# A change to a kernel

A Trainium2 kernel in raw Bass. Each change is traced through the code before it is run; then its result is given, and at the end why.

## The inputs

From the reference program:

~~~python
D_MODEL = 1024
BATCH = 1
SEQ = 256
DEPTH = 2
CHUNK = 64
Q_BLOCK = 128
RMS_EPS = 1e-6
ROPE_THETA = 10000.0
NEG_INF = -1e30
A_HEADS = 16
A_KV_HEADS = 2
A_GROUP = A_HEADS // A_KV_HEADS
A_HEAD_DIM = 64
A_WINDOW = 128
A_WIN_CHUNKS = A_WINDOW // CHUNK
B_HEADS = 8
B_Q_LORA = 384
B_KV_LORA = 256
B_NOPE = 64
B_ROPE = 32
B_V = 64
B_QK = B_NOPE + B_ROPE
D_FF = 4 * D_MODEL
IN_SPLITS = (A_HEADS * A_HEAD_DIM, A_KV_HEADS * A_HEAD_DIM, A_KV_HEADS * A_HEAD_DIM,
             B_Q_LORA, B_KV_LORA + B_ROPE, D_MODEL, D_MODEL)
IN_COLS = sum(IN_SPLITS)
IN_OFFSETS = tuple(int(v) for v in np.cumsum(IN_SPLITS)[:-1])
kernel_name = "hybrid_swa_sink_mla_gated_encoder"
_drawn_inputs = setup_inputs
def setup_inputs(seed: int = 0) -> dict:
    key = jax.random.key(seed)
    ks = jax.random.split(key, 24)
    def w(k, shape, fan_in):
        return jax.random.normal(k, shape, jnp.float32) * fan_in ** -0.5
    def gain(k, n):
        return 1.0 + 0.05 * jax.random.normal(k, (DEPTH, n), jnp.float32)
    x = jax.random.normal(ks[0], (BATCH, SEQ, D_MODEL), jnp.float32)
    positions = jnp.broadcast_to(jnp.arange(SEQ, dtype=jnp.int32)[None, :], (BATCH, SEQ))
    return {
        "x": x,
        "positions": positions,
        "g_mix_pre": gain(ks[1], D_MODEL),
        "g_mix_post": gain(ks[2], D_MODEL),
        "g_mlp_pre": gain(ks[3], D_MODEL),
        "g_mlp_post": gain(ks[4], D_MODEL),
        "w_in": w(ks[5], (DEPTH, D_MODEL, IN_COLS), D_MODEL),
        "b_gate": 0.1 * jax.random.normal(ks[6], (DEPTH, 2, D_MODEL), jnp.float32),
        "sinks": 0.5 * jax.random.normal(ks[7], (DEPTH, A_HEADS), jnp.float32),
        "q_norm": gain(ks[8], B_Q_LORA),
        "kv_norm": gain(ks[9], B_KV_LORA),
        "w_uq": w(ks[10], (DEPTH, B_Q_LORA, B_HEADS * B_QK), B_Q_LORA),
        "w_ukv": w(ks[11], (DEPTH, B_KV_LORA, B_HEADS * (B_NOPE + B_V)), B_KV_LORA),
        "w_oa": w(ks[12], (DEPTH, A_HEADS * A_HEAD_DIM, D_MODEL), A_HEADS * A_HEAD_DIM),
        "w_ob": w(ks[13], (DEPTH, B_HEADS * B_V, D_MODEL), B_HEADS * B_V),
        "w_out": w(ks[14], (DEPTH, D_MODEL, D_MODEL), D_MODEL),
        "w_mlp_in": w(ks[15], (DEPTH, D_MODEL, D_FF), D_MODEL),
        "w_mlp_out": w(ks[16], (DEPTH, D_FF, D_MODEL), D_FF),
    }
def setup_inputs(seed=0):
    import zlib
    import numpy as np
    out = dict(_drawn_inputs(seed))
    spreads = {}
    factors = {'sinks': 8.0}
    for name, (base, spread) in spreads.items():
        noise = np.random.default_rng([zlib.crc32(name.encode()), seed]).standard_normal(out[name].shape)
        drawn = base * np.exp(spread * noise) if base else spread * noise
        out[name] = __import__('jax').numpy.asarray(drawn.astype(out[name].dtype))
    for name, factor in factors.items():
        out[name] = (out[name] * factor).astype(out[name].dtype)
    return out
~~~

## The kernel

This version passes the check below. Parts that the changes do not touch are left out, as marked.

~~~python
from contextlib import ExitStack
import concourse.bass as bass
import numpy as np
from concourse import mybir
F32 = mybir.dt.float32
F32R = mybir.dt.float32r
I32 = mybir.dt.int32
BF16 = mybir.dt.bfloat16
ALU = mybir.AluOpType
ACT = mybir.ActivationFunctionType
AX = mybir.AxisListType.X
P = 128
D = 1024
SEQ = 256
DEPTH = 2
CHUNK = 64
TT = SEQ // P
KD = D // P
# ... lines 19 to 21 left out
AH, AKV, AD = 16, 2, 64
AG = AH // AKV
BH, BQL, BKL, BN, BR, BV = 8, 384, 256, 64, 32, 64
BQK = BN + BR
DFF = 4 * D
COL = 512
# ... lines 28 to 31 left out
SCALE_A = AD ** -0.5
SCALE_B = BQK ** -0.5
NCHUNK = SEQ // CHUNK
BK = BQK + NCHUNK
NPAIR = AG // 2
NGAIN = KD + KD + KQ + KV
G_PRE, G_MLP, G_QN, G_KVN = 0, KD, 2 * KD, 2 * KD + KQ
GAINS = ((G_PRE, KD), (G_MLP, KD), (G_QN, KQ), (G_KVN, KV))
LOADS = (
# ... lines 41 to 44 left out
NL = len(LOADS)
NP = 2 * NL
RAW = 4
RING = 4
# ... lines 49 to 53 left out
def transfers(n):
    upto = sum(KQ if LOADS[m][0] in ("uqp", "uqn") else 1 for m in range(n % RAW, n + 1, RAW))
    return upto, sum(KQ if LOADS[m][0] in ("uqp", "uqn") else 1 for m in range(n % RAW, NL, RAW))
def piece_rows(p):
# ... lines 58 to 80 stand in the diff
    out += [("xm", t, h) for t in range(TT) for h in range(2)]
    out += [("h", t) for t in range(TT)]
    return out
FILLS = fill_order()
NF = len(FILLS)
FILL = {name: i for i, name in enumerate(FILLS)}
# ... lines 87 to 93 left out
SUMS = {n: i for i, n in enumerate((s, t) for s in ("x", "cq", "ckv", "mixpost", "xm", "mlppost") for t in range(TT))}
NSUM = len(SUMS)
SUM_PARTS = [(n, h) for n in SUMS for h in range(2 if n[0] in ("mixpost", "mlppost") else 1)]
NPART = len(SUM_PARTS)
WIDTH = {"x": D, "cq": BQL, "ckv": BKL, "mixpost": D, "xm": D, "mlppost": D}
# ... lines 99 to 101 left out
    def count(self, per_layer, n, per_j=0):
        value = self.l * per_layer + n
        return value if self.j is None else value + self.j * per_j
class Steps:
    def __init__(self, eng, sem, per_layer=0, per_j=0):
        self.eng, self.sem, self.per_layer, self.per_j, self.n, self.pos = eng, sem, per_layer, per_j, 0, None
    def link(self, instruction):
        instruction.then_inc(self.sem, 1)
        self.n += 1
        self.eng.wait_ge(self.sem, self.n if self.pos is None else self.pos.count(self.per_layer, self.n, self.per_j))
def build(nc, x_d, pos_d, g_mix_pre, g_mix_post, g_mlp_pre, g_mlp_post, w_in, b_gate, sinks_d, q_norm,
          kv_norm, w_uq, w_ukv, w_oa, w_ob, w_out, w_mlp_in, w_mlp_out, out_d):
    ctx = ExitStack()
    with ctx:
        def sb(name, shape, dt=F32):
            return ctx.enter_context(nc.sbuf_tensor(name, shape, dt))
        def sem(name):
            return ctx.enter_context(nc.semaphore(name))
        raw = sb("raw", [P, RAW, 4 * COL])
        w_hi = sb("w_hi", [P, RING, 2 * COL], F32R)
        w_lo = sb("w_lo", [P, RING, 2 * COL], F32R)
        s1_both = sb("s1_both", [P, 2, KD, SEQ], F32R)
        s1_hi, s1_lo = s1_both[:, 0], s1_both[:, 1]
        s2_hi = sb("s2_hi", [P, KD, SEQ], F32R)
        s2_lo = sb("s2_lo", [P, KD, SEQ], F32R)
# ... lines 127 to 129 left out
        tok = sb("tok", [P, TT, D])
        gate_a = sb("gate_a", [P, TT, D])
        gate_b = sb("gate_b", [P, TT, D])
# ... lines 133 to 144 stand in the diff
        probsT = sb("probsT", [P, 4, COL])
        neg_m = sb("neg_m", [P, TT * (AH + BH)])
        row_max = sb("row_max", [P, TT * (AH + BH)])
        row_sum = sb("row_sum", [P, TT * (AH + BH)])
        sink_e = sb("sink_e", [P, TT * AH])
        denom = sb("denom", [P, TT * (AH + BH)])
        neg_sink = sb("neg_sink", [P, AKV * NPAIR])
        sink_in = sb("sink_in", [P, AH])
# ... lines 153 to 157 left out
        rstd = sb("rstd", [P, NSUM])
# ... lines 159 to 166 left out
        pos_f = sb("pos_f", [P, TT])
        freq = sb("freq", [P, AD // 2])
# ... lines 169 to 174 stand in the diff
        raw_full = [sem(f"raw_full{i}") for i in range(RAW)]
        hi_ready = sem("hi_ready")
        lo_ready = sem("lo_ready")
        piece_used = sem("piece_used")
        tile0_done = sem("tile0_done")
        tp_full = sem("tp_full")
# ... lines 181 to 184 left out
        sums_ready = sem("sums_ready")
        rstd_ready = sem("rstd_ready")
# ... lines 187 to 193 stand in the diff
        scores_ready = sem("scores_ready")
        neg_max = sem("neg_max")
        sink_arg = sem("sink_arg")
        sink_exp = sem("sink_exp")
        probs_ready = sem("probs_ready")
        denom_ready = sem("denom_ready")
        denom_inverse = sem("denom_inverse")
        probs_scaled = sem("probs_scaled")
        y_hi = sem("y_hi")
        pv_done = sem("pv_done")
# ... lines 204 to 232 left out
        angles = sem("angles")
        sines = sem("sines")
# ... lines 235 to 248 left out
        def split_view(buf, p):
            k0, k1 = piece_rows(p)
            return buf[:, p % RING, 0:(k1 - k0) * LOADS[p // 2][2]]
        def stationary(name):
            kind = name[0]
            if kind in ("x", "xm"):
                _, t, h = name
                return s1_hi, s1_lo, 4 * h, 4, t
            if kind == "cq":
                return s2_hi, s2_lo, 0, KQ, name[1]
# ... lines 259 to 265 stand in the diff
            if kind == "h":
                return s2_hi, s2_lo, 0, 4, name[1]
        def bank(name):
            return tp[FILL[name] % 2]
        def bank_done(name):
            return tp_done[FILL[name] % 2]
        def bank_turn(pos, name):
            return pos.count(NF // 2, 1 + FILL[name] // 2 + 1)
        def bank_of_h(buf, b):
            return buf[:, b, 0:COL].rearrange("p (k n) -> p k n", k=2)
        h_banks = sc + tp
# ... lines 277 to 287 stand in the diff
            n = 2 * heads * half
# ... lines 289 to 382 left out
        def _(pool):
# ... lines 384 to 431 left out
            def sink_terms(pos, i):
                kind, t, gr, h, n = QUANTA[i]
                c = q_col(i)
                pool.wait_ge(probs_ready, pos.count(NQ, i + 1))
                pool.wait_ge(sink_exp, pos.count(NA, i + 1))
# ... lines 437 to 448 stand in the diff
                steps.per_layer = 31
                steps.pos, steps.n, first = pos, origin, origin
# ... lines 451 to 459 left out
                for name, c0, N in (("cq", 0, BQL), ("ckv", BQL, BKL)):
                    for t in range(TT):
                        to_rstd(pos, (name, t))
                    for t in range(TT):
                        c = SUMS[(name, t)]
                        pool.wait_ge(rstd_ready, pos.count(NSUM, c + 1))
                        rows = latent[:, t, c0:c0 + N]
                        g.tensor_tensor(rows, rows, rstd[:, c:c + 1].to_broadcast([P, N]), ALU.mult).then_inc(latent_scaled, 1)
                if l == 0:
                    pool.wait_ge(rstd_ready, 3 * TT)
# ... lines 470 to 486 stand in the diff
                    kp = latent[:, t, BQL + BKL:BQL + BKL + BR]
                    pool_rope(kp.rearrange("p (h c d) -> p h c d", h=1, c=2), 1, BR // 2, t, 2).then_inc(pool_roped, 1)
                    pool.wait_ge(pool_roped, pos.count(6, 2 * POOL_ROPED["kpe"] + t + 1))
                for t in range(TT):
                    pool.wait_ge(proj_out, pos.count(10, 2 * PROJ["uqp"] + t + 1))
                    qb = gate_b[:, t, 0:BH * BR].rearrange("p (h c d) -> p h c d", h=BH, c=2)
                    pool_rope(qb, BH, BR // 2, t, 2).then_inc(pool_roped, 1)
# ... lines 494 to 519 left out
        def _(act):
# ... lines 521 to 532 left out
            def hi(pos, upto):
                while state[0] <= upto:
                    p = state[0]
                    n = p // 2
                    if pos.l == 0 and pos.j is None and p == 0:
                        act.wait_ge(first_loaded, 16)
                    elif p % 2 == 0 or p == 1:
                        loads, in_layer = transfers(n)
                        act.wait_ge(raw_full[n % RAW], pos.count(16 * in_layer, 16 * loads, 16))
                    act.wait_ge(piece_used, pos.count(NP, p + 1, 8))
                    src, high = in_order(p, raw_view(p), split_view(w_hi, p))
                    s.copy(high, src).then_inc(hi_ready, 1)
                    state[0] += 1
            def turned_hi(pos, name):
# ... lines 547 to 560 left out
                if col is None:
                    s.activation(dst, src, ACT.Copy, scale=0.5 if kind == "mix" else 1.0).then_inc(tp_hi, 1)
                    return
                for k in range(nk):
                    ins = s.activation(dst[:, k, :], src[:, k, :], ACT.Copy, scale=gain[:, col + k:col + k + 1])
                ins.then_inc(tp_hi, 1)
# ... lines 567 to 579 stand in the diff
                    for i in range(4):
                        ins = s.copy(qT_b[BN:BQK, i::4, :], b[i * BR:(i + 1) * BR, :].rearrange("p (h n) -> p h n", h=2))
                ins.then_inc(bank_done(name), 1)
# ... lines 583 to 606 left out
            def used(pos, p, per_j=8):
                act.wait_ge(piece_used, pos.count(NP, RING + p + 1, per_j))
# ... lines 609 to 626 left out
            def h_hi_of(pos, j, k0, p):
                if p is not None:
                    used(pos, p)
                for b in range(2):
                    act.wait_ge(h_ready, pos.count(TT * MJ, TT * j + b + 1, TT))
# ... lines 632 to 644 stand in the diff
            state = [0]
            for l in range(DEPTH):
# ... lines 647 to 670 left out
                for t in range(TT):
# ... lines 672 to 680 left out
                    s.activation(k_a[:, t, :, 0:AD], acc[t][:, 0:AKV * AD].rearrange("p (g d) -> p g d", g=AKV), ACT.Copy,
                                 scale=rs(("x", t))).then_inc(proj_out, 1)
                act.wait_ge(rest_now, 1)
# ... lines 684 to 690 stand in the diff
                for t in range(TT):
                    s.copy(gate_b[:, t, 0:BH * BR], sc[0][:, t * BH * BR:(t + 1) * BH * BR]).then_inc(proj_out, 1)
                hi(pos, 22)
                used(pos, 19)
                for u in range(2):
                    nope_copy(qT_b, 4 * u, acc[u])
# ... lines 697 to 702 stand in the diff
                for c, p in ((0, 25), (1, 27)):
                    hi(pos, p + 3 - c)
                    used(pos, p)
                    nope_copy(kT_b, 4 * c, acc[2 * c])
                    for t in range(TT):
# ... lines 708 to 721 stand in the diff
                            hi(pos, P_STEP + 3 + 2 * r)
# ... lines 723 to 791 left out
        def _(dve):
# ... lines 793 to 831 left out
            def lo(pos, upto):
                while state[0] <= upto:
                    p = state[0]
                    dve.wait_ge(hi_ready, pos.count(NP, p + 1, 8))
                    src, high, low = in_order(p, raw_view(p), split_view(w_hi, p).bitcast(F32), split_view(w_lo, p))
                    v.tensor_tensor(low, src, high, ALU.subtract).then_inc(lo_ready, 1)
                    state[0] += 1
# ... lines 839 to 873 left out
            def sum_h(pos, j, p, banks=h_banks):
                dve.wait_ge(piece_used, pos.count(NP, RING + p + 1, 8))
                for b in range(2):
                    dve.wait_ge(h_ready, pos.count(TT * MJ, TT * (j - 1) + b + 1, TT))
                    for f in range(2):
                        bank = banks[2 * b + f]
# ... lines 880 to 882 left out
            def turned_copy(pos, name):
                dve.wait_ge(tp_full, pos.count(NF, FILL[name] + 1))
# ... lines 885 to 902 stand in the diff
                n = QUANTA[i][4]
                c = q_col(i)
                if i < NA:
                    dve.wait_ge(denom_ready, pos.count(NA, i + 1))
                else:
                    dve.wait_ge(probs_ready, pos.count(NQ, i + 1))
                v.reciprocal(denom[:, c:c + n], (denom if i < NA else row_sum)[:, c:c + n]).then_inc(denom_inverse, 1)
# ... lines 910 to 914 left out
            def used(pos, p):
                dve.wait_ge(piece_used, pos.count(NP, RING + p + 1))
# ... lines 917 to 919 left out
            def wait_rstd(pos, name):
# ... lines 921 to 943 stand in the diff
                    dve.wait_ge(pool_roped, pos.count(6, 6))
# ... lines 945 to 962 left out
            def update_x(pos, name, which, between=None, before=None):
# ... lines 964 to 978 left out
                for c in range(2):
                    cols = slice(c * COL, (c + 1) * COL)
                    v.scalar_tensor_tensor(out=x[:, t, cols], in0=probs[:, c, :], scalar=rs(name), in1=x[:, t, cols],
                                           op0=ALU.mult, op1=ALU.add).then_inc(x_ready[t], 1)
                dve.wait_ge(x_ready[t], pos.count(4, 4 + 2 * which))
            state = [0]
            origin = steps.n
# ... lines 986 to 992 stand in the diff
                    lo(pos, 1)
# ... lines 994 to 1012 left out
                lo(pos, 18)
# ... lines 1014 to 1033 stand in the diff
                        row_maxima(pos, i)
                    for i in quanta_of(r):
                        if i < NA:
# ... lines 1037 to 1046 stand in the diff
                            lo(pos, P_STEP + 3 + 2 * r)
                    if r % 2 == 1 and r < 8:
# ... lines 1049 to 1117 left out
        def _(pe):
# ... lines 1119 to 1131 left out
            def turn(pos, name, blocks):
                b = bank(name)
                pe.wait_ge(bank_done(name), pos.count(NF // 2, FILL[name] // 2 + 1))
                for i, src in reversed(list(enumerate(blocks))):
                    rows = src.free_size()
                    ins = nc.tensor.transpose(b[0:rows, i * P:(i + 1) * P], src, ident[:, :])
                ins.then_inc(tp_full, 1)
            def turned(pos, name):
                pe.wait_ge(bank_done(name), bank_turn(pos, name))
            def product(pos, p, k0, stat, banks, start=False, stop=False, tiles=(0, 1), release=True, mark=None,
                        free=None, between=None):
                a, b = piece_rows(p)
                N = LOADS[p // 2][2]
                h, low = stat
                pe.wait_ge(lo_ready, pos.count(NP, 2 * RAW + p + 1, 8))
                wh = split_view(w_hi, p).rearrange("p (k n) -> p k n", k=b - a)
                wl = split_view(w_lo, p).rearrange("p (k n) -> p k n", k=b - a)
                for t in tiles:
                    if free is not None:
                        free(t)
                    tk = slice(t * P, (t + 1) * P)
                    for k in range(b - a):
                        kk = k0 + a + k
                        if k == 0 and between is not None:
                            between()
                        mm(banks[t][:, 0:N], h[:, kk, tk], wh[:, k, :], start=(start and k == 0), stop=False)
                        mm(banks[t][:, 0:N], h[:, kk, tk], wl[:, k, :], start=False, stop=False)
                        ins = mm(banks[t][:, 0:N], low[:, kk, tk], wh[:, k, :], start=False,
                                 stop=(stop and k == b - a - 1))
                if release:
                    ins.then_inc(piece_used, 1)
                elif mark is not None:
                    ins.then_inc(mark, 1)
# ... lines 1165 to 1170 left out
            def first_product(pos, p0, kind, turned0=False):
                N = LOADS[p0 // 2][2]
# ... lines 1173 to 1203 left out
                for i in range(4):
                    part(1, s1_hi, w_lo, [i])
# ... lines 1206 to 1227 stand in the diff
                pe.wait_ge(lo_ready, pos.count(NP, 2 * RAW + p + 1))
                wh, wl = (split_view(w, p).rearrange("p (k n) -> p k n", k=b - a) for w in (w_hi, w_lo))
# ... lines 1230 to 1240 left out
            def token_piece(pos, p, stat, k0, bank, cols, first, last):
# ... lines 1242 to 1253 left out
                ins.then_inc(piece_used, 1)
            def turn_h0(pos):
# ... lines 1256 to 1306 stand in the diff
                    if yi >= 2:
                        pe.wait_ge(y_out, pos.count(NY, yi - 1))
                y = acc[2 + yi % 2]
                for pair in range(n // 2):
                    cols = slice((h // 2 + pair) * P, (h // 2 + pair + 1) * P)
                    for b in range(w // P):
                        for odd in range(2):
                            a = 2 * pair + odd
                            pt = probsT[:, i % 4, (b * n + a) * P:(b * n + a + 1) * P]
                            vv = v_b[:, b, (h + a) * BV:(h + a + 1) * BV]
                            ins = mm(y[odd * BV:(odd + 1) * BV, cols], vv, pt, start=(b == 0), stop=(b == w // P - 1))
                ins.then_inc(pv_done, 1)
# ... lines 1319 to 1323 left out
            for l in range(DEPTH):
# ... lines 1325 to 1330 left out
                def latent_free(n):
                    return lambda t: pe.wait_ge(latent_out, pos.count(2 * TT, n * TT + t + 1))
                for i, p in enumerate(range(8, 12)):
                    product(pos, p, 4 * (i // 2), s1, pair[0], i == 0, i == 3, free=latent_free(0) if i == 0 else None)
# ... lines 1335 to 1343 stand in the diff
                    token_piece(pos, p, s2, 0, sc[0], lambda w, k: w[:, k, :], p == 16, p == 17)
                for p in (18, 19):
                    turned_piece(pos, p, s2, 0, pair[0], lambda w, k, f: w[:, k, f * P:(f + 1) * P], p == 18, p == 19,
                                 free=projected(pos, "kv"))
                pe.wait_ge(pool_roped, pos.count(6, 2 * POOL_ROPED["kpe"] + 2))
                turn(pos, ("kA",), [k_a[:, t, g, :] for g in range(AKV) for t in range(TT)])
                turn(pos, ("kpe",), [latent[:, t, BQL + BKL:BQL + BKL + BR] for t in range(TT)])
                pe.wait_ge(proj_out, pos.count(10, 2 * PROJ["uqp"] + 2))
# ... lines 1352 to 1358 stand in the diff
                        first, last = p % 2 == 0, p % 2 == 1
                        turned_piece(pos, p, s2, KQ, pair[c][0:1], lambda w, k, f: w[:, k, f * P:(f + 1) * P],
                                     first, last, free=free, release=False)
                        if first:
                            free(1)
                        token_piece(pos, p, s2, KQ, pair[c][1], lambda w, k: w[:, k, 4 * BN:COL], first, last)
# ... lines 1365 to 1384 stand in the diff
                            product(pos, p, 4 * (i % 4 // 2), s2, sc, i % 4 == 0, i % 4 == 3)
# ... lines 1386 to 1392 stand in the diff
                product(pos, 50, 0, yb, pair[0], True, False, free=gate_free(pos, "g3"))
# ... lines 1394 to 1464 left out
def kernel(**inputs):
# ... lines 1466 to 1470 left out
    for name in _INS:
        a = np.ascontiguousarray(inputs[name])
        arrays["in_" + name] = a
        args.append(nc.dram_tensor("in_" + name, a.shape, mybir.dt.from_np(a.dtype), kind="ExternalInput").ap())
# ... lines 1475 to 1478 left out
~~~

## The check

Each version is built for the chip and then run in the instruction-level simulator with its race detector on. The run must end, and the outputs must be finite and agree with the reference within bounds. A version can fail by a data race, a semaphore race, a deadlock, NaN or inf, wrong values, a read of memory that it has not written, or a refusal by the build. The simulator fills memory that was never written with NaN and refuses most reads of bytes that still belong to an earlier tile.

## Change 1, to the kernel above

~~~diff
--- before.py
+++ after.py
@@ -58,23 +58,23 @@
     nk = LOADS[p // 2][1]
     cut = (nk + 1) // 2
     return (0, cut) if p % 2 == 0 else (cut, nk)
-QUANTA = ([("A", 1, 0, 0, NPAIR), ("A", 0, 0, 0, 8), ("A", 1, 1, NPAIR, NPAIR)]
-          + [("A", c, g, NPAIR * g, NPAIR) for g in range(AKV) for c in (2, 3)]
+QUANTA = ([("A", t, g, odd, 4) for g in range(AKV) for t in range(TT) for odd in range(2)]
           + [("B", 0, 0, h, 4) for h in (0, 4)] + [("B", 1, 0, h, 2) for h in (0, 2, 4, 6)])
 NQ = len(QUANTA)
 NA = sum(q[0] == "A" for q in QUANTA)
 CONST_STEPS = 10
 NROUND = 10
 P_STEP = 28
-YLAST = [1, 2, 4, 6, 8, 12]
+YLAST = [1, 3, 5, 7, 9, 13]
 NY = len(YLAST)
 def quanta_of(r):
-    return [i for i in (2 * r - 1, 2 * r) if 0 <= i < NQ]
+    return [i for i in (2 * r, 2 * r + 1) if 0 <= i < NQ]
 def valued_in(r):
     return quanta_of(r - 2) + quanta_of(r - 1) if r % 2 == 0 else []
 def fill_order():
     out = [("x", t, h) for t in range(TT) for h in range(2)]
-    out += [("cq", 0), ("cq", 1), ("angles",), ("ckv",), ("kA",), ("kpe",), ("qpe",)]
+    out += [("cq", 0), ("cq", 1), ("ckv",), ("kA",), ("kpe",), ("qA", 0, 0), ("qA", 0, 1), ("qpe",)]
+    out += [("qA", 1, 0), ("qA", 1, 1)]
     for r in range(NROUND):
         out += [("P", i) for i in quanta_of(r - 1)]
     out += [("mix", c, t) for c in range(2) for t in range(TT)]
@@ -133,12 +133,13 @@
         relu_h = sb("relu_h", [P, TT, COL])
         latent = sb("latent", [P, TT, BQL + BKL + BR])
         k_a = tok[:, 1, COL:D].rearrange("p (t g c) -> p t g c", t=TT, g=AKV)
-        turned_cs = tok[:, 0, COL:D].rearrange("p (a n) -> p a n", a=2)
         v_ends = sb("v_ends", [P, NCHUNK - 1, AKV, AD])
         v_first = sb("v_first", [P, AKV, 2 * AD])
         v_b = sb("v_b", [P, TT, BH * BV])
-        qT_a = sb("qT_a", [P, AKV, NCHUNK, 2, NPAIR // 2, 2 * CHUNK])
-        kT_a = sb("kT_a", [P, 2, AKV, SEQ])
+        q_a = sb("q_a", [P, TT, COL])
+        q_sin = sb("q_sin", [P, COL])
+        qT_a = sb("qT_a", [P, AKV, NCHUNK, NPAIR, CHUNK])
+        kT_a = sb("kT_a", [P, AKV, SEQ])
         qT_b = sb("qT_b", [BK, BH, SEQ])
         kT_b = sb("kT_b", [BK, BH, SEQ])
         probs = sb("probs", [P, 2, COL])
@@ -169,6 +170,8 @@
         ang, turns = (probsT[:, 3, a * AD:(a + 1) * AD].rearrange("p (t i) -> p t i", t=TT) for a in range(2))
         cost = sb("cost", [P, TT, AD // 2])
         sint = sb("sint", [P, TT, 2, AD // 2])
+        cos_x = sb("cos_x", [P, TT, AD // 2])
+        sin_x = sb("sin_x", [P, TT, 2, AD // 2])
         acc = [ctx.enter_context(nc.psum_tensor(f"acc{i}", [P, COL], F32)) for i in range(4)]
         sc = [ctx.enter_context(nc.psum_tensor(f"sc{i}", [P, COL], F32)) for i in range(2)]
         tp = [ctx.enter_context(nc.psum_tensor(f"tp{i}", [P, COL], F32)) for i in range(2)]
@@ -187,7 +190,8 @@
         latent_out = sem("latent_out")
         proj_out = sem("proj_out")
         q_multiplied = sem("q_multiplied")
-        angle_rows = sem("angle_rows")
+        q_roped = sem("q_roped")
+        tables_scaled = sem("tables_scaled")
         pool_roped = sem("pool_roped")
         latent_scaled = sem("latent_scaled")
         k_pe_spread = sem("k_pe_spread")
@@ -259,7 +263,7 @@
             if kind == "y":
                 yi = name[1]
                 if yi < 4:
-                    return s2_hi, s2_lo, 4 * (yi % 2), 4, yi // 2
+                    return s2_hi, s2_lo, 4 * (yi // 2), 4, yi % 2
                 return yb_hi, yb_lo, 0, 4, yi - 4
             if kind == "mix":
                 return s1_hi, s1_lo, 4 * name[1], 4, name[2]
@@ -277,11 +281,32 @@
         first_h_banks = sc + acc[2:4]
         def q_col(i):
             kind, t, g, h, n = QUANTA[i]
-            return t * AKV * NPAIR + h if kind == "A" else TT * AH + t * BH + h
-        scaled_cs = gate_a[:, 0, 0:COL].rearrange("p (a t r i) -> p a t r i", a=2, t=TT, r=4)
-        def quantum_shape(i):
+            return 4 * i if kind == "A" else TT * AH + t * BH + h
+        def chunks_of(t):
+            return (1, 0) if t == 0 else (2, 3)
+        def quantum_parts(i):
             kind, t, g, h, n = QUANTA[i]
-            return n, COL // n
+            if kind == "A" and t == 0:
+                return (0, 2, P), (2, 2, CHUNK)
+            return ((0, n, COL // n),)
+        def quantum_blocks(i):
+            cols, c0 = [], 0
+            for a, n, w in quantum_parts(i):
+                for _ in range(n):
+                    cols.append(slice(c0, c0 + w))
+                    c0 += w
+            return cols
+        def quantum_views(i, bank, stat):
+            c0 = 0
+            for a, n, w in quantum_parts(i):
+                yield bank[:, c0:c0 + n * w].rearrange("p (a w) -> p a w", a=n), stat[:, q_col(i) + a:q_col(i) + a + n]
+                c0 += n * w
+        def by_chunk(stat, i):
+            c = q_col(i)
+            return stat[:, c:c + 4].rearrange("p (c u) -> p c u", c=2)
+        def sinks_of(i):
+            kind, t, g, odd, n = QUANTA[i]
+            return neg_sink[:, 4 * g + 2 * odd:4 * g + 2 * odd + 2].unsqueeze(1).to_broadcast([P, 2, 2])
         def first_of_y(i):
             return next(y for y in range(NY) if i <= YLAST[y])
         def rope(eng, steps, scratch, q, heads, half, t, stride):
@@ -437,12 +462,10 @@
                 g.tensor_tensor(denom[:, c:c + n], row_sum[:, c:c + n], sink_e[:, c:c + n], ALU.add)\
                     .then_inc(denom_ready, 1)
             def scale_probs(pos, i):
-                n, w = quantum_shape(i)
-                c = q_col(i)
                 pool.wait_ge(denom_inverse, pos.count(NQ, i + 1))
-                view = probs[:, i % 2, :].rearrange("p (a w) -> p a w", a=n)
-                g.tensor_tensor(view, view, denom[:, c:c + n].unsqueeze(2).to_broadcast([P, n, w]),
-                                ALU.mult).then_inc(probs_scaled, 1)
+                for view, inverse in quantum_views(i, probs[:, i % 2], denom):
+                    ins = g.tensor_tensor(view, view, inverse.unsqueeze(2).to_broadcast(list(view.shape)), ALU.mult)
+                ins.then_inc(probs_scaled, 1)
             origin = steps.n
             for l in range(DEPTH):
                 pos = Pos(l)
@@ -470,17 +493,15 @@
                     tables()
                 pool.wait_ge(rstd_ready, pos.count(NSUM, TT))
                 for t in range(TT):
-                    scale = rstd[:, SUMS[("x", t)]:SUMS[("x", t)] + 1].unsqueeze(2).to_broadcast([P, 4, AD // 2])
-                    for a, table in enumerate((cost[:, t, :], sint[:, t, 1, :])):
-                        ins = g.tensor_tensor(scaled_cs[:, a, t], table.unsqueeze(1).to_broadcast([P, 4, AD // 2]), scale,
-                                              ALU.mult)
-                ins.then_inc(angle_rows, 1)
+                    scale = rstd[:, SUMS[("x", t)]:SUMS[("x", t)] + 1]
+                    g.tensor_tensor(cos_x[:, t], cost[:, t], scale.to_broadcast([P, AD // 2]), ALU.mult)
+                    ins = g.tensor_tensor(sin_x[:, t], sint[:, t], scale.unsqueeze(2).to_broadcast([P, 2, AD // 2]), ALU.mult)
+                ins.then_inc(tables_scaled, 1)
                 for t in range(TT):
                     pool.wait_ge(proj_out, pos.count(10, 2 * PROJ["kv"] + t + 1))
                     halves = k_a[:, t, :, :].rearrange("p h (u c d) -> p h u c d", u=2, c=2)
                     steps.link(pool_rope(halves[:, :, 0], AKV, AD // 2, t, 1))
-                    g.tensor_copy(halves[:, :, 1, 0], halves[:, :, 0, 1])
-                    g.tensor_scalar(halves[:, :, 1, 1], halves[:, :, 0, 0], -1.0, None, ALU.mult).then_inc(pool_roped, 1)
+                    g.tensor_copy(halves[:, :, 1], halves[:, :, 0]).then_inc(pool_roped, 1)
                     pool.wait_ge(pool_roped, pos.count(6, t + 1))
                 for t in range(TT):
                     pool.wait_ge(latent_out, pos.count(2 * TT, TT + t + 1))
@@ -567,13 +588,11 @@
             def turned_copy(pos, name):
                 act.wait_ge(tp_full, pos.count(NF, FILL[name] + 1))
                 b = bank(name)
-                if name[0] == "angles":
-                    ins = s.copy(turned_cs, b[:, :].rearrange("p (a n) -> p a n", a=2))
+                if name[0] == "qA":
+                    ins = s.copy(qT_a[:, name[1], 2 * name[2]:2 * name[2] + 2].rearrange("p c f q -> p f c q"),
+                                 b[:, :].rearrange("p (f c q) -> p f c q", f=NPAIR, c=2))
                 elif name[0] == "kA":
-                    rows = b[:, :].rearrange("p (g n) -> p g n", g=AKV)
-                    s.copy(kT_a[:, 0], rows)
-                    s.copy(kT_a[0:AD, 1], rows[AD:P])
-                    ins = s.copy(kT_a[AD:P, 1], rows[0:AD])
+                    ins = s.copy(kT_a[:, :, :], b[:, :].rearrange("p (g n) -> p g n", g=AKV))
                 elif name[0] == "kpe":
                     ins = s.copy(kT_b[BN:BQK, 0, :], b[0:BR, 0:SEQ])
                 else:
@@ -632,13 +651,12 @@
                     s.copy(s2_hi[:, k0 + 2 * b:k0 + 2 * b + 2, :], bank_of_h(tok, b)).then_inc(h_hi, 1)
             def exps(pos, i):
                 kind, t, g, h, n = QUANTA[i]
-                n, w = quantum_shape(i)
                 c = q_col(i)
                 act.wait_ge(neg_max, pos.count(NQ, i + 1))
                 if i >= 2:
                     act.wait_ge(tp_full, pos.count(NF, FILL[("P", i - 2)] + 1))
-                for a in range(n):
-                    ins = s.activation(probs[:, i % 2, a * w:(a + 1) * w], sc[i % 2][:, a * w:(a + 1) * w],
+                for a, cols in enumerate(quantum_blocks(i)):
+                    ins = s.activation(probs[:, i % 2, cols], sc[i % 2][:, cols],
                                        ACT.Exp, bias=neg_m[:, c + a:c + a + 1], scale=SCALE_A if kind == "A" else SCALE_B,
                                        accum_out=row_sum[:, c + a:c + a + 1])
                 ins.then_inc(probs_ready, 1)
@@ -684,7 +702,6 @@
                 turned_hi(pos, ("cq", 0))
                 turned_hi(pos, ("cq", 1))
                 hi(pos, 18)
-                turned_copy(pos, ("angles",))
                 turned_hi(pos, ("ckv",))
                 hi(pos, 20)
                 used(pos, 17)
@@ -697,6 +714,9 @@
                 hi(pos, 23)
                 turned_copy(pos, ("kA",))
                 turned_copy(pos, ("kpe",))
+                hi(pos, 24)
+                for t in range(TT):
+                    turned_copy(pos, ("qA", 0, t))
                 hi(pos, 25)
                 turned_copy(pos, ("qpe",))
                 hi(pos, 26)
@@ -708,14 +728,17 @@
                         ins = s.copy(v_b[:, t, 4 * c * BV:4 * (c + 1) * BV], acc[2 * c + 1][:, t * 4 * BV:(t + 1) * 4 * BV])
                     ins.then_inc(proj_out, 1)
                 for r in range(NROUND):
-                    for i in (2 * r - 1, 2 * r):
-                        if 0 <= i < NQ:
+                    for i in (2 * r, 2 * r + 1):
+                        if i < NQ:
                             exps(pos, i)
                         if 0 <= i < NA:
                             c, n = q_col(i), QUANTA[i][4]
                             act.wait_ge(sink_arg, pos.count(NA, i + 1))
                             s.activation(sink_e[:, c:c + n], sink_e[:, c:c + n], ACT.Exp).then_inc(sink_exp, 1)
-                        if i % 2 == 1:
+                        if i == 1:
+                            for t in range(TT):
+                                turned_copy(pos, ("qA", 1, t))
+                        if i % 2 == 0:
                             for yi in range(NY):
                                 if YLAST[yi] in valued_in(r - 1):
                                     y_high(pos, yi)
@@ -885,18 +908,20 @@
                 i = name[1]
                 if i >= 4:
                     dve.wait_ge(pv_done, pos.count(NQ, i - 3))
-                v.tensor_copy(probsT[:, i % 4, :], bank(name)[:, :]).then_inc(bank_done(name), 1)
-            def multiply_q(pos, c, u):
-                src = (acc[2:4], sc)[c][u][:, :].rearrange("p (x c q) -> p x c q", x=2, c=NCHUNK)
-                for odd in range(2):
-                    rows = slice(odd * AD, (odd + 1) * AD)
-                    for a in range(2):
-                        to = slice((a + odd) % 2 * AD, ((a + odd) % 2 + 1) * AD)
-                        table = turned_cs[rows, a].rearrange("p (c q) -> p c q", c=NCHUNK).unsqueeze(1)\
-                            .to_broadcast([AD, 2, NCHUNK, CHUNK])
-                        ins = v.tensor_tensor(qT_a[to, c, :, odd, u].rearrange("p c (x q) -> p x c q", x=2), src[rows], table,
-                                              ALU.mult)
-                ins.then_inc(q_multiplied, 1)
+                used_cols = quantum_blocks(i)[-1].stop
+                v.tensor_copy(probsT[:, i % 4, 0:used_cols], bank(name)[:, 0:used_cols]).then_inc(bank_done(name), 1)
+            def rope_q(pos, g, t):
+                src = (acc[2:4], sc)[g][t][:, :].rearrange("p (h c d) -> p h c d", h=AG, c=2)
+                q, sines = (u.rearrange("p (h c d) -> p h c d", h=AG, c=2) for u in (q_a[:, t, :], q_sin[:, :]))
+                shape = [P, AG, 2, AD // 2]
+                if pos.l + g + t > 0:
+                    dve.wait_ge(q_roped, pos.count(4, 2 * g + t))
+                if g == 1:
+                    dve.wait_ge(tp_full, pos.count(NF, FILL[("qA", 0, t)] + 1))
+                v.tensor_tensor(sines, src[:, :, ::-1, :], sin_x[:, t].unsqueeze(1).to_broadcast(shape), ALU.mult)
+                v.tensor_tensor(q, src, cos_x[:, t].unsqueeze(1).unsqueeze(1).to_broadcast(shape), ALU.mult)                    .then_inc(q_multiplied, 1)
+                dve.wait_ge(q_multiplied, pos.count(4, 2 * g + t + 1))
+                v.tensor_tensor(q, q, sines, ALU.add).then_inc(q_roped, 1)
             def turned(pos, name):
                 turned_lo(pos, name) if name in HI_FILL else turned_copy(pos, name)
             def invert(pos, i):
@@ -921,23 +946,19 @@
                 dve.wait_ge(rstd_ready, pos.count(NSUM, SUMS[name] + 1))
             def row_maxima(pos, i):
                 kind, t, g, h, n = QUANTA[i]
-                n, w = quantum_shape(i)
                 c = q_col(i)
                 dve.wait_ge(scores_ready, pos.count(NQ, i + 1))
-                steps.link(v.tensor_reduce(row_max[:, c:c + n],
-                                           sc[i % 2][:, :].rearrange("p (h k) -> p h k", h=n), AX, ALU.max))
+                for scores, maxima in quantum_views(i, sc[i % 2], row_max):
+                    ins = v.tensor_reduce(maxima, scores, AX, ALU.max)
+                steps.link(ins)
                 if kind == "A":
-                    v.scalar_tensor_tensor(out=neg_m[:, c:c + n], in0=row_max[:, c:c + n], scalar=-SCALE_A,
-                                           in1=neg_sink[:, h:h + n], op0=ALU.mult,
-                                           op1=ALU.min).then_inc(neg_max, 1)
+                    v.scalar_tensor_tensor(out=by_chunk(neg_m, i), in0=by_chunk(row_max, i), scalar=-SCALE_A, in1=sinks_of(i),
+                                           op0=ALU.mult, op1=ALU.min).then_inc(neg_max, 1)
                 else:
                     v.tensor_scalar(neg_m[:, c:c + n], row_max[:, c:c + n], -SCALE_B, None, ALU.mult).then_inc(neg_max, 1)
             def sink_argument(pos, i):
-                kind, t, g, h, n = QUANTA[i]
-                c = q_col(i)
                 dve.wait_ge(neg_max, pos.count(NQ, i + 1))
-                v.tensor_tensor(sink_e[:, c:c + n], neg_m[:, c:c + n], neg_sink[:, h:h + n],
-                                ALU.subtract).then_inc(sink_arg, 1)
+                v.tensor_tensor(by_chunk(sink_e, i), by_chunk(neg_m, i), sinks_of(i), ALU.subtract).then_inc(sink_arg, 1)
             def gate_logits(pos, c):
                 used(pos, P_STEP + 4 * c + 3)
                 if c == 0:
@@ -986,7 +1007,7 @@
             for l in range(DEPTH):
                 pos = Pos(l)
                 steps.pos, steps.n, first = pos, origin, origin
-                steps.per_layer = 17
+                steps.per_layer = 18
                 if l == 0:
                     dve.wait_ge(gains_now, 1)
                     take_angles()
@@ -1014,20 +1035,20 @@
                 dve.wait_ge(sinks_loaded, pos.count(16, 16))
                 for x_ in range(2):
                     rows = slice(x_ * CHUNK, (x_ + 1) * CHUNK)
-                    v.tensor_scalar(neg_sink[rows, :].rearrange("p (u o) -> p u o", o=2),
-                                    sink_in[rows, :].rearrange("p (u x o) -> p u x o", x=2, o=2)[:, :, x_], -1.0, None, ALU.mult)
+                    v.tensor_scalar(neg_sink[rows, :].rearrange("p (g o u) -> p g u o", g=AKV, o=2),
+                                    sink_in[rows, :].rearrange("p (g u x o) -> p g u x o", g=AKV, x=2, o=2)[:, :, :, x_], -1.0,
+                                    None, ALU.mult)
+                dve.wait_ge(tables_scaled, pos.count(1, 1))
+                used(pos, 15)
+                rope_q(pos, 0, 0)
                 turned(pos, ("ckv",))
                 lo(pos, 20)
-                dve.wait_ge(bank_done(("angles",)), bank_turn(pos, ("angles",)))
-                used(pos, 15)
-                multiply_q(pos, 0, 0)
-                lo(pos, 22)
-                multiply_q(pos, 0, 1)
+                rope_q(pos, 0, 1)
                 lo(pos, 26)
                 used(pos, 23)
-                multiply_q(pos, 1, 0)
-                lo(pos, 28)
-                multiply_q(pos, 1, 1)
+                rope_q(pos, 1, 0)
+                lo(pos, 27)
+                rope_q(pos, 1, 1)
                 lo(pos, 30)
                 for r in range(NROUND):
                     for i in quanta_of(r):
@@ -1037,10 +1058,10 @@
                             sink_argument(pos, i)
                     for i in quanta_of(r - 1):
                         turned(pos, ("P", i))
-                    for i in (2 * r - 1, 2 * r):
-                        if 0 <= i < NQ:
+                    for i in (2 * r, 2 * r + 1):
+                        if i < NQ:
                             invert(pos, i)
-                        if i % 2 == 1:
+                        if i % 2 == 0:
                             for yi in range(NY):
                                 if YLAST[yi] in valued_in(r - 1):
                                     y_low(pos, yi)
@@ -1206,22 +1227,6 @@
                     if i % 2 == 0:
                         turned(pos, (kind, 1, i // 2))
                     part(1, s1_lo, w_hi, [i], last=True, release=True)
-            def turned_product(pos, p, banks, free=None, between=None):
-                for i in range(4):
-                    if i == 2 and between is not None:
-                        between()
-                    pe.wait_ge(lo_ready, pos.count(NP, 2 * RAW + p + i + 1, 8))
-                    wh, wl = (split_view(w, p + i).rearrange("p (k n) -> p k n", k=2) for w in (w_hi, w_lo))
-                    for f in range(4):
-                        if i == 0 and f % 2 == 0 and free is not None:
-                            free(f // 2)
-                        out, cols = banks[f // 2][:, (f % 2) * SEQ:(f % 2 + 1) * SEQ], slice(f * P, (f + 1) * P)
-                        for k in range(2):
-                            kk = 2 * i + k
-                            mm(out, wh[:, k, cols], s1_hi[:, kk, :], start=(i == 0 and k == 0 and f % 2 == 0), stop=False)
-                            mm(out, wh[:, k, cols], s1_lo[:, kk, :], start=False, stop=False)
-                            ins = mm(out, wl[:, k, cols], s1_hi[:, kk, :], start=False, stop=(i == 3 and k == 1 and f % 2 == 1))
-                    ins.then_inc(piece_used, 1)
             def turned_piece(pos, p, stat, k0, banks, block, first, last, free=None, release=True):
                 h, low = stat
                 a, b = piece_rows(p)
@@ -1256,51 +1261,60 @@
                 for t in range(TT):
                     pe.wait_ge(h_ready, pos.count(TT * MJ, t + 1))
                     turn(pos, ("h", t), [tok[:, t, k * P:(k + 1) * P] for k in range(4)])
+            def scores_a(pos, i):
+                kind, t, g, h, n = QUANTA[i]
+                if i >= 2:
+                    pe.wait_ge(probs_ready, pos.count(NQ, i))
+                for a, cols in enumerate(quantum_blocks(i)):
+                    c, u = chunks_of(t)[a // 2], a % 2
+                    for odd in range(2):
+                        rows = slice(odd * AD, (odd + 1) * AD)
+                        ins = mm(sc[odd][:, cols], qT_a[rows, g, c, 2 * u:2 * u + 2, :].rearrange("p x q -> p (x q)"),
+                                 kT_a[rows, g, max(c - 1, 0) * CHUNK:(c + 1) * CHUNK], start=(a == 0), stop=(a == n - 1))
+                        if a == n - 1:
+                            ins.then_inc(scores_ready, 1)
             def scores(pos, i):
                 kind, t, g, h, n = QUANTA[i]
-                n, w = quantum_shape(i)
-                if i >= 2:
-                    pe.wait_ge(probs_ready, pos.count(NQ, i - 1))
+                pe.wait_ge(probs_ready, pos.count(NQ, i - 1))
                 b = sc[i % 2]
-                for a in range(n):
-                    if kind == "A":
-                        group, r = divmod(h + a, NPAIR)
-                        q = qT_a[:, group, t, r % 2, r // 2, :]
-                        k = kT_a[:, r % 2, group, max(t - 1, 0) * CHUNK:(t + 1) * CHUNK]
-                    else:
-                        q = qT_b[:, h + a, t * P:(t + 1) * P]
-                        k = kT_b[:, h + a, 0:w]
-                    ins = mm(b[:, a * w:(a + 1) * w], q, k, start=(a == 0), stop=(a == n - 1))
+                for a, cols in enumerate(quantum_blocks(i)):
+                    ins = mm(b[:, cols], qT_b[:, h + a, t * P:(t + 1) * P], kT_b[:, h + a, 0:COL // n], start=(a == 0),
+                             stop=(a == n - 1))
                 ins.then_inc(scores_ready, 1)
             def turn_probs(pos, i):
-                n, w = quantum_shape(i)
+                kind, t, g, h, n = QUANTA[i]
                 pe.wait_ge(probs_scaled, pos.count(NQ, i + 1))
                 if i < NA:
-                    blocks = [probs[:, i % 2, b * P:(b + 1) * P] for b in range(COL // P)]
+                    blocks = [probs[:, i % 2, b * P:(b + 1) * P] for b in range(quantum_blocks(i)[-1].stop // P)]
                 else:
+                    w = COL // n
                     blocks = [probs[:, i % 2, a * w + b * P:a * w + (b + 1) * P] for b in range(w // P) for a in range(n)]
                 turn(pos, ("P", i), blocks)
             def values_a(pos, i):
-                kind, c, g, h, n = QUANTA[i]
-                turned(pos, ("P", i))
+                kind, t, g, h, n = QUANTA[i]
+                for odd in range(2):
+                    turned(pos, ("P", i + odd))
                 yi = first_of_y(i)
-                if yi >= 2 and i - 1 in YLAST:
+                if yi >= 2:
                     pe.wait_ge(y_out, pos.count(NY, yi - 1))
-                cols = slice(c % 2 * CHUNK, (c % 2 + 1) * CHUNK)
-                outs = [acc[2 + gg][:, :].rearrange("p (a x n) -> p a x n", a=2, x=2)[:, :, :, cols] for gg in range(AKV)]
-                if c == 0:
-                    for gg in range(AKV):
-                        pt = probsT[:, i % 4, gg * SEQ:(gg + 1) * SEQ].rearrange("p (a x q) -> p a x q", a=2, x=2)
-                        ins = mm(outs[gg], v_first[:, gg, :], pt, start=True, stop=True)
-                else:
-                    pt = probsT[:, i % 4, :].rearrange("p (a e x q) -> p e a x q", a=2, e=2, x=2)
-                    for odd in range(2):
-                        rows = slice(odd * AD, (odd + 1) * AD)
-                        ins = mm(outs[g][rows], v_ends[:, c - 1, g, :], pt[:, odd], start=True, stop=True)
-                ins.then_inc(pv_done, 1)
+                y = acc[2 + yi % 2][:, :].rearrange("p (u x n) -> p u x n", u=2, x=2)
+                for j, c in enumerate(chunks_of(t)):
+                    cols = slice(c % 2 * CHUNK, (c % 2 + 1) * CHUNK)
+                    for u in range(2 if c == 0 else 1):
+                        for odd in range(2):
+                            rows, pt = slice(odd * AD, (odd + 1) * AD), probsT[:, (i + odd) % 4, :]
+                            if c == 0:
+                                ins = mm(y[rows, u, :, cols], v_first[:, g, u * AD:(u + 1) * AD],
+                                         pt[:, SEQ:SEQ + P].rearrange("p (x q) -> p x q", x=2), start=True, stop=True)
+                            else:
+                                ins = mm(y[rows, :, :, cols], v_ends[:, c - 1, g, :],
+                                         pt[:, j * SEQ:(j + 1) * SEQ].rearrange("p (u x q) -> p u x q", u=2, x=2), start=True,
+                                         stop=True)
+                            if j == 1 and (u == 1 or c > 0):
+                                ins.then_inc(pv_done, 1)
             def values(pos, i):
                 kind, t, g, h, n = QUANTA[i]
-                n, w = quantum_shape(i)
+                w = COL // n
                 yi = first_of_y(i)
                 turned(pos, ("P", i))
                 if i - 1 in YLAST:
@@ -1335,9 +1349,8 @@
                 for t in range(TT):
                     pe.wait_ge(latent_scaled, pos.count(2 * TT, t + 1))
                     turn(pos, ("cq", t), [latent[:, t, k * P:(k + 1) * P] for k in range(KQ)])
-                turned_product(pos, 12, pair[1], free=latent_free(1))
-                pe.wait_ge(angle_rows, pos.count(1, 1))
-                turn(pos, ("angles",), [scaled_cs[:, a, t].rearrange("p r i -> p (r i)") for a in range(2) for t in range(TT)])
+                for i, p in enumerate(range(12, 16)):
+                    product(pos, p, 4 * (i // 2), s1, pair[1], i == 0, i == 3, free=latent_free(1) if i == 0 else None)
                 pe.wait_ge(latent_scaled, pos.count(2 * TT, 2 * TT))
                 turn(pos, ("ckv",), [latent[:, t, BQL + k * P:BQL + (k + 1) * P] for t in range(TT) for k in range(KV)])
                 for p in (16, 17):
@@ -1352,7 +1365,16 @@
                 def turn_q_pe():
                     pe.wait_ge(pool_roped, pos.count(6, 2 * POOL_ROPED["qB"] + 2))
                     turn(pos, ("qpe",), [gate_b[:, t, b * P:(b + 1) * P] for b in range(2) for t in range(TT)])
-                turned_product(pos, 20, sc, between=turn_q_pe)
+                def turn_q_a(g):
+                    for t in range(TT):
+                        pe.wait_ge(q_roped, pos.count(4, 2 * g + t + 1))
+                        turn(pos, ("qA", g, t), [q_a[:, t, f * P:(f + 1) * P] for f in range(NPAIR)])
+                for i, p in enumerate(range(20, 24)):
+                    if i == 1:
+                        turn_q_a(0)
+                    if i == 2:
+                        turn_q_pe()
+                    product(pos, p, 4 * (i // 2), s1, sc, i == 0, i == 3)
                 turned(pos, ("ckv",))
                 for c, free in enumerate((projected(pos, "uqn"), lambda t: pe.wait_ge(q_multiplied, pos.count(4, t + 1)))):
                     for p in (24 + 2 * c, 25 + 2 * c):
@@ -1365,20 +1387,33 @@
                 turned(pos, ("kA",))
                 pe.wait_ge(consts_ready, CONST_STEPS)
                 for r in range(NROUND):
-                    for i in (2 * r - 1, 2 * r):
-                        if i < 2:
-                            pe.wait_ge(q_multiplied, pos.count(4, 3 if r == 0 else 4))
+                    for i in quanta_of(r):
+                        if i == 0:
+                            pe.wait_ge(q_multiplied, pos.count(4, 4))
                         if i == NA:
                             turned(pos, ("qpe",))
                             pe.wait_ge(k_pe_spread, pos.count(1, 1))
-                        if 0 <= i < NQ:
+                        if i in (0, 4):
+                            for t in range(TT):
+                                turned(pos, ("qA", i // 4, t))
+                        if i >= NA:
                             scores(pos, i)
-                        if i - 2 in quanta_of(r - 1):
+                        elif i % 2 == 0:
+                            scores_a(pos, i)
+                        if i >= NA:
                             turn_probs(pos, i - 2)
+                    for i in quanta_of(r - 1):
+                        if i + 2 < NA:
+                            turn_probs(pos, i)
+                    if r == NQ // 2:
+                        for i in quanta_of(r - 1):
+                            turn_probs(pos, i)
                     for i in (2 * r, 2 * r + 1):
                         p, free = P_STEP + i, None
                         if i % 4 == 0 and i < 16:
                             free = projected(pos, "ukv0") if i == 0 else gate_free(pos, f"g{i // 4 - 1}")
+                        if i == 1:
+                            turn_q_a(1)
                         if i < 16:
                             product(pos, p, 4 * (i % 4 // 2), s1, pair[0], i % 4 == 0, i % 4 == 3, free=free)
                         else:
@@ -1386,7 +1421,10 @@
                     if r == 2:
                         pe.wait_ge(proj_out, pos.count(10, 2 * PROJ["ukv1"] + 2))
                     for i in valued_in(r):
-                        (values_a if i < NA else values)(pos, i)
+                        if i >= NA:
+                            values(pos, i)
+                        elif i % 2 == 0:
+                            values_a(pos, i)
                 pe.wait_ge(y_out, pos.count(NY, NY))
                 product(pos, 48, 0, s2, pair[1], True, False)
                 product(pos, 49, 0, s2, pair[1])
~~~

### Trace

1. Hunks in order.
 - QUANTA becomes 8 A quanta (g, t, odd) and 6 B. YLAST, quanta_of and fill_order change (`angles` out, four `qA` in).
 - SBUF: `turned_cs` goes; `q_a`, `q_sin`, `cos_x`, `sin_x` come; `qT_a` and `kT_a` are reshaped.
 - Semaphores: `angle_rows` goes; `q_roped` and `tables_scaled` come.
 - `stationary("y")` and the quantum helpers change.
 - GpSimd: `scale_probs`, rope tables, duplicated K.
 - ScalarE: `qA` copies, `kA` copy, `exps`, and a round loop over `(2 * r, 2 * r + 1)` with test `i % 2 == 0`.
 - VectorE: `rope_q`, `row_maxima`, sinks, `steps.per_layer` 17 to 18, the same loop change.
 - TensorE: `turned_product` goes; `turn_q_a`, `scores_a`, `values_a` and the turn order change.

2. Counts. NA = 8 and NQ = 14. The VectorE `steps.link` in `row_maxima` runs 14 times instead of 13, which matches 17 to 18. Fills before `mix` go from 4+7+13 = 24 to 4+10+14 = 28, so NF stays even if it was and later fills keep their bank parity. YLAST [1,3,5,7,9,13] makes y0..y3 = (g0,t0), (g0,t1), (g1,t0), (g1,t1), and `4 * (yi // 2)`, `yi % 2` agree.

3. Turn order against fill order. TensorE turns ckv, kA, kpe, then qA 0 before piece 21, qpe before piece 22, and qA 1 before piece 29. P0,P1 come in r=1, P2,P3 in r=2, P4,P5 in r=3, P6 and P7 after scores 8 and 9 in r=4, P8,P9 in r=5, P10,P11 in r=6, and P12,P13 at r = 7 = NQ // 2. This equals FILLS, so each `bank_done` count meets its own bank.

4. Do the scores have the right shapes and banks? For t=0 the blocks are columns 0:128, 128:256 (chunk 1, keys 0:128) and 256:320, 320:384 (chunk 0, keys 0:64). For t=1 they are four of 128. `mm(sc[odd][:, cols], ...)` uses rows 0:64 for odd=0 and 64:128 for odd=1, so two row tiles go to two banks. The Trainium skill's PSUM page forbids two row tiles in one bank at the same time; `sc[odd]` closes that. `start=(a == 0)` clears the bank's bits once, and later blocks overwrite disjoint columns.

5. Do q and k arrive under the names read? `q_a` block f holds heads 2f and 2f+1. Its transpose lands as (f, c, q) and is copied into `qT_a[:, g, 2t:2t+2]` as f c q. K is written to both 64-column halves, so both row halves of `kT_a` hold it. `sin_x` and `cos_x` are written by GpSimd before `tables_scaled`, which VectorE waits on. `q_sin` is rewritten only after `q_roped` of the prior trip. These accesses are ordered.

6. Values. P slots are `i % 4`; `values_a` raises `pv_done` twice, once per odd, on the last product that reads that slot, and P4 waits for 1, P5 for 2. r=2 values 0..3 and r=4 values 4..7, ahead of the P copies that reuse the slots. Closed.

7. The loop bounds changed while the pieces staged inside the rounds did not. Does round 0 still start? In the old ScalarE loop r=0 ran i = -1 first. `0 <= -1` is false, so no `exps`; `-1 % 2 == 1` in Python is true, so `hi(pos, P_STEP + 3 + 2 * r)` = `hi(pos, 31)` ran before `exps(0)`. In the new loop i = 0 comes first: `if i < NQ: exps(pos, 0)`, then the sink exponential, and only then, under `if i % 2 == 0:`, `hi(pos, 31)`.

8. How far has ScalarE staged before round 0? The printed calls are hi(22), hi(23), hi(24), hi(25), hi(26), then `for c, p in ((0, 25), (1, 27)): hi(pos, p + 3 - c)`, which gives hi(28) and 27+3-1 = hi(29). `while state[0] <= upto` includes the bound, so pieces 0..29 are split and `hi_ready` stands at 30 in layer 0. The lines from hi(23) to `for r` are contiguous apart from the callees; `turned_copy` as printed contains no staging, and the copies take no staging argument.

9. What does VectorE need before its round 0? The lines are `lo(pos, 27)`, `rope_q(pos, 1, 1)`, `lo(pos, 30)`, `for r in range(NROUND)`, and `row_maxima`. In `lo`, piece 30 executes `dve.wait_ge(hi_ready, pos.count(NP, p + 1, 8))`, that is `hi_ready >= 31` in layer 0. The 31st increment is the `s.copy(high, src).then_inc(hi_ready, 1)` of piece 30, which lies in `hi(pos, 31)`.

10. Does `exps(0)` depend on VectorE passing that wait? `exps` begins with `act.wait_ge(neg_max, pos.count(NQ, i + 1))`, so `neg_max >= 1`. `neg_max` is raised only in `row_maxima`, after `lo(pos, 30)` in VectorE's program. VectorE waits for `hi_ready` 31; ScalarE, held at `neg_max` 1, cannot reach piece 30. Each stands behind the other in its own in-order stream.

11. Could another engine break the cycle? TensorE needs `q_multiplied` 4 for `scores_a(0)`, which `rope_q(1,1)` gives before `lo(30)`, so scores 0 and 1 finish. TensorE then runs product 28, whose `lo_ready` need is met by pieces up to 29, and holds at `turn_q_a(1)` for bank turns: the tp slot of qA 1 follows earlier copies that are done. Product 29 may finish too. None of these raises `hi_ready` or `neg_max`. In the old order `hi(31)` needed `piece_used` only up to 32, which is piece 27, so it passed there.

12. Remaining places, briefly. VectorE's own loop moved `lo(31)` after `invert(0)`, which waits on `denom_ready`, hence on `probs_ready`; this follows the held `exps(0)` and adds nothing earlier. `k_a` and the sink layout show no fault.

13. Weighing. No race, shape or value fault was found before round 0 of layer 0. The cycle of steps 7 to 10 holds on every schedule, because both streams are in program order and no other printed increment can meet either wait. The forecast is a stop in layer 0, with ScalarE at `neg_max` and VectorE at `hi_ready`.

Verdict before the run: it deadlocks (chance of passing: 4 in 100).

### Result

The version deadlocked.

~~~text
DeadlockException: Deadlock detected!
simulate(): machine quiescent with 58 timeline(s) still parked — deadlock:
  core 0 I-104: parked on SemWait { wait: SyncWait { sync_type: semaphore, id: 105, ant_name: Some("lo_ready"), wait_mode: sem_ge_imm, wait_value: Some(40), wait_reg: None }, receive_overhead_ns: 0 }
  core 0 I-1053: parked on SemWait { wait: SyncWait { sync_type: semaphore, id: 127, ant_name: Some("neg_max"), wait_mode: sem_ge_imm, wait_value: Some(1), wait_reg: None }, receive_overhead_ns: 8 }
  core 0 I-2208: parked on SemWait { wait: SyncWait { sync_type: semaphore, id: 104, ant_name: Some("hi_ready"), wait_mode: sem_ge_imm, wait_value: Some(31), wait_reg: None }, receive_overhead_ns: 7 }
[cut]
~~~

## Trying a fix

Steps 7 to 10 found this fault: the message's `hi_ready` 31 is piece 30 in VectorE's `lo(pos, 30)`, and `neg_max` 1 is ScalarE's `exps(0)`. `lo_ready` 40 is likely a load behind them; the message is cut. VectorE should stage only through piece 29 before round 0.

~~~diff
--- before.py
+++ after.py
@@ -1050,5 +1050,5 @@
                 lo(pos, 27)
                 rope_q(pos, 1, 1)
-                lo(pos, 30)
+                lo(pos, 29)
                 for r in range(NROUND):
                     for i in quanta_of(r):
~~~

ScalarE has staged piece 29 before round 0, so `lo(pos, 29)` ends and `row_maxima` can raise `neg_max`. Pieces 30 and 31 follow in round 0 through `hi(pos, 31)` and `lo(pos, 31)`, before products 30 and 31 in round 1. No increment count or space changes. The later rounds recount cleanly for staging, bank turns and `pv_done`; the risk is a second fault in values or left-out lines that the stop concealed. Chance of passing: 85 in 100.

The patched version passed the check.

The pass confirms the cause, and the concealed second fault that the forecast feared did not show; the patched version was not run on a chip. It cures the cycle and adds no wait. It gives up VectorE's staging of piece 30 ahead of round 0. ScalarE could instead split that piece before `exps(0)`. Reading `lo_ready` as a load was a guess at left-out lines.

## Why change 1 failed

The deciding rule comes from the code: an engine's program reaches an increment only after the waits ahead of it. The old loop was protected by i = -1: `0 <= -1` skipped `exps`, and `-1 % 2 == 1` staged pieces 30 and 31 first. The Trainium skill's page on hangs lists unsatisfiable semaphore waits among the usual causes, so a chip would hang as well (not run).

The trace in hindsight. The trace's forecast of a deadlock was right. Steps 7 to 10 decided it.

Step 11 is false where it says that TensorE "holds at `turn_q_a(1)` for bank turns". Those fills are numbers 12 and 13. Their banks were last used by fills 10 and 11, ("qA", 0, 1) and ("qpe",), which ScalarE copies before the rounds. TensorE therefore passes, finishes product 29, whose need of `lo_ready` 38 is met, and stops in round 1 at `scores_a(2)`, at `probs_ready` 2.

Step 10's "raised only in `row_maxima`" could not be checked in the left-out lines. The parked wait settles that no increment had come by then. Step 2's "even if it was" can be settled from the printed `fill_order`: 4 `mix`, 4 `xm` and 2 `h` fills follow, so NF goes from 34 to 38, both even.

The weighing in step 13 reached no further than round 0 of layer 0. The patched version's pass shows that the check finds no further fault in the later rounds or in layer 1.

To carry over. When a change renumbers the trips of a loop that also stages later work, check what the old first trip did with its out-of-range index. Then check whether a wait that another engine passes before its own loop still gets its increment ahead of every wait that needs an increment from that engine's loop.
